# A change to a kernel

A Trainium2 kernel in Tile. Each change is traced through the code before it is run; then its result is given, and at the end why.

## The inputs

From the reference program:

~~~python
D_MODEL = 2048
BATCH = 1
SEQ = 256
DEPTH = 1
DEC_BATCH = 8
DEC_SEQ = 4
PAST_LEN = 2048
PAGE_SIZE = 128
MIX_WIDTH = D_MODEL
ATTN_WIDTH = MIX_WIDTH // 2
HG_WIDTH = MIX_WIDTH - ATTN_WIDTH
QK_DIM = 64
V_DIM = 2 * QK_DIM
ATTN_HEADS = ATTN_WIDTH // V_DIM
ATTN_KV_HEADS = ATTN_HEADS // 2
ATTN_GROUP = ATTN_HEADS // ATTN_KV_HEADS
HG_EXPAND = 128
HG_V_DIM = 128
HG_HEADS = HG_WIDTH // HG_V_DIM
HG_F_DIM = HG_HEADS * HG_EXPAND
Q_COLS = ATTN_HEADS * 2 * QK_DIM
K_COLS = ATTN_KV_HEADS * 2 * QK_DIM
V_COLS = ATTN_KV_HEADS * V_DIM
IN_COLS = Q_COLS + K_COLS + V_COLS + 2 * HG_F_DIM + 2 * HG_WIDTH
Q_BLOCK = 128
HG_CHUNK = 64
N_GROUPS = 4
EXPERTS_PER_GROUP = 4
N_EXPERTS = N_GROUPS * EXPERTS_PER_GROUP
TOP_K_INNER = 2
D_FF_EXPERT = D_MODEL // 4
NORM_EPS = 1e-6
ALIBI_MAX_BIAS = 8.0
kernel_name = "hymba_diffattn_hgrn2_hmoe_step"
~~~

The reference program's inputs, by name, type and shape:

~~~text
x_prompt: float32 [1, 256, 2048]
x_sample: float32 [8, 4, 2048]
cache_k: float32 [1, 160, 128, 4, 128]
cache_v: float32 [1, 160, 128, 4, 128]
state_hgrn: float32 [1, 8, 8, 128, 128]
page_table: int32 [8, 16]
c_prompt: float32 [1, 2048]
c_sample: float32 [8, 2048]
norm1_g: float32 [1, 2048]
norm2_g: float32 [1, 2048]
w_ada: float32 [1, 2048, 12288]
b_ada: float32 [1, 12288]
w_in: float32 [1, 2048, 6144]
q_norm_g: float32 [1, 64]
k_norm_g: float32 [1, 64]
lambda_q1: float32 [1, 64]
lambda_k1: float32 [1, 64]
lambda_q2: float32 [1, 64]
lambda_k2: float32 [1, 64]
subln_g: float32 [1, 128]
hg_lower_bound: float32 [2, 1024]
hg_norm_g: float32 [1, 128]
w_out: float32 [1, 2048, 2048]
w_router_group: float32 [1, 2048, 4]
b_router_group: float32 [1, 4]
w_router_expert: float32 [1, 4, 2048, 4]
b_router_expert: float32 [1, 4, 4]
w_exp_gate: float32 [1, 16, 2048, 512]
w_exp_up: float32 [1, 16, 2048, 512]
w_exp_down: float32 [1, 16, 512, 2048]
~~~

## The kernel

This version passes the check below. Parts that the changes do not touch are left out, as marked.

~~~python
from contextlib import ExitStack
from itertools import islice
import numpy as np
import concourse.bass as bass
import concourse.tile as tile
import concourse.bacc as bacc
from concourse import mybir
from concourse.bass import ds
F32 = mybir.dt.float32
F32R = mybir.dt.float32r
I32 = mybir.dt.int32
U8 = mybir.dt.uint8
# ... lines 13 to 17 left out
KC = 16
NP_TOK = 256
NS_TOK = 32
NT = NP_TOK + NS_TOK
# ... lines 22 to 26 left out
EPS = 1e-6
NEG = 1.0e30
LEVELS = (64, 32, 16, 8, 4, 2, 1)
CAP = 64
# ... lines 31 to 38 stand in the diff
    "attn": {"pm": [7], "acc": [0, 1, 2], "misc": [3, 4, 5, 6]},
    "mid": {"pm": [7], "acc": [0, 1], "misc": [3, 4], "ck": [5], "cl": [6], "cp": [2]},
    "hgrn": {"pm": [7], "acc": [0, 1], "misc": [2, 3], "ck": [5], "cl": [4], "cp": [6]},
    "late": {"pm": [7], "acc": [0, 1, 2], "misc": [3, 4, 5, 6]},
    "out": {"pm": [7], "acc": [0, 1, 2, 3], "misc": [4, 5, 6]},
    "experts": {"acc": [0, 1], "py": [2, 7], "misc": [3, 4, 5, 6]},
# ... lines 45 to 55 left out
H1 = 48
M2 = 8
XR = 1
M3 = 8
# ... lines 60 to 65 stand in the diff
        nonlocal n
        a = np.asarray(a, np.float32).reshape(128, -1)
        cols[name] = (n, n + a.shape[1])
        parts.append(a)
        n += a.shape[1]
    p = np.arange(128)
    put("ident", np.eye(128))
# ... lines 73 to 90 left out
    put("selb", (p[:, None, None] == 32 * np.arange(4)[None, :, None] + 1 + (tok // 4)[None, None, :]))
# ... lines 92 to 99 left out
        same = (p[:, None] // (2 * h)) == (q // (2 * h))
# ... lines 101 to 106 left out
def weave(*streams):
    live = [[g, n, 0] for g, n in streams if n]
    while live:
        s = min(live, key=lambda x: x[2] / x[1])
        try:
            next(s[0])
# ... lines 113 to 115 left out
class Step:
# ... lines 117 to 124 left out
    def c(self, name, rows=128):
        a, b = COLS[name]
        return self.cst[0:rows, a:b]
    def mm(self, out, lhsT, rhs, start, stop):
        self.nc.tensor.matmul(out, lhsT=lhsT, rhs=rhs, start=start, stop=stop)
    def tr(self, out, in_):
        n = in_.shape[0]
        self.nc.tensor.transpose(out, in_, self.ident[0:n, 0:n])
    def copy(self, out, in_):
        self.flip ^= 1
        if self.flip:
            self.nc.scalar.copy(out, in_)
        else:
            self.nc.vector.tensor_copy(out, in_)
    def slab(self, kind, shape):
# ... lines 140 to 143 left out
        n = self.nslab.get(kind, 0)
# ... lines 145 to 154 left out
    def bank(self, kind, name):
        turns = self.banks[kind]
        n = self.nbank.get(kind, 0)
        self.nbank[kind] = n + 1
        return self.ps.tile([128, 512], F32, tag=f"b{turns[n % len(turns)]}", name=name, bufs=1)
    def acc(self, name):
        return self.bank("acc", name)
    def misc(self, name):
        return self.bank("misc", name)
# ... lines 164 to 169 left out
    def start(self, const, small):
# ... lines 171 to 177 left out
        self.ident = self.c("ident")
# ... lines 179 to 189 left out
        self.cT = const.tile([128, KC, 32], F32, name="cT")
        nc.vector.memset(self.cT, 0.0)
        p = self.misc("pc")
        for k in range(KC):
            self.tr(p[:, k * 16:k * 16 + 9], sc[:, k * 128:(k + 1) * 128])
        self.begun = nc.vector.tensor_copy(self.cT[:, :, 0:9], p[:, 0:256].rearrange("p (k r) -> p k r", r=16)[:, :, 0:9]).ins
    def gains(self, const):
        nc, io, small = self.nc, self.io, self.first
        rows = small.tile([51, 128], F32, name="rows")
        nc.gpsimd.dma_start(rows[0:16, :], io["norm1_g"][0].rearrange("(r c) -> r c", c=128))
        nc.gpsimd.dma_start(rows[16:32, :], io["hg_lower_bound"].rearrange("a (r c) -> (a r) c", c=128))
        for i in range(2):
            nc.gpsimd.dma_start(rows[32:33, 64 * i:64 * i + 64], io["q_norm_g"])
        nc.gpsimd.dma_start(rows[33:34, :], io["subln_g"])
        nc.gpsimd.dma_start(rows[34:35, :], io["hg_norm_g"])
        nc.gpsimd.dma_start(rows[35:51, :], io["norm2_g"][0].rearrange("(r c) -> r c", c=128))
# ... lines 206 to 208 left out
        self.tr(p[:, 0:51], rows)
# ... lines 210 to 273 left out
    def norm1(self):
        self.hT = self.mix.tile([128, KC, NT], F32, tag="mixT", name="hT")
        for i in range(3):
            x = self.first.tile([128, 2048], F32, tag="x", name="x", bufs=2)
            xn = self.first.tile([128, 2048], F32, tag="xn", name="xn", bufs=2)
            if i < 2:
                self.x_in(x, i)
                self.norm_rows(x, i, xn)
                for q in range(4):
# ... lines 283 to 286 left out
                    self.copy(self.hT[:, q * 4:q * 4 + 4, i * 128:(i + 1) * 128], p.rearrange("p (k t) -> p k t", k=4))
            else:
# ... lines 289 to 294 left out
                self.copy(self.hT[:, :, 256:288].rearrange("p (k j) t -> p k j t", j=4),
                          p.rearrange("p (k j t) -> p k j t", k=4, j=4))
    def bias(self, out, r, cols, stop):
        self.mm(out, self.ident[0:48, r:r + 1].to_broadcast([48, 32]), self.bada[:, cols], False, stop)
    def ada_quarter(self, q):
# ... lines 300 to 303 left out
        for g in range(2):
            cols = slice(g * 128, g * 128 + 128)
# ... lines 306 to 315 left out
            for j in range(4):
                self.bias(pm[32 * j:32 * j + 32, cols], g * 8 + q * 2 + j // 2, slice(j % 2 * 128, j % 2 * 128 + 128), True)
            nc.scalar.copy(row[:, cols], pm[:, cols])
# ... lines 319 to 321 left out
            out = self.mt[g][:, q * 4:q * 4 + 4, :]
# ... lines 323 to 328 left out
    def ada(self, g):
        nc = self.nc
        row = self.mod.tile([128, 512], F32, name=f"mrow{g}", tag="row3" if g == 3 else "row")
        self.mrow[g] = row
        pm = self.bank("pm", "pm")
        for k in range(KC):
# ... lines 335 to 340 left out
            if k < KC - 1:
                yield
        for h in range(2):
            cols = slice(256 * h, 256 * h + 256)
            for j in range(4):
                self.bias(pm[32 * j:32 * j + 32, cols], g * 8 + 2 * j + h, slice(0, 256), h == 1)
        nc.scalar.copy(row, pm)
        if g < 5:
            self.mt[g] = self.mod.tile([128, KC, 9], F32, name=f"mt{g}")
# ... lines 350 to 352 left out
            out = self.mt[g].rearrange("p (j q) r -> p q j r", q=4)
# ... lines 354 to 361 left out
    def modulated(self):
        self.mt[0], self.mt[1] = (self.first.tile([128, KC, 9], F32, name=f"mt{g}") for g in range(2))
        hi, lo = (self.parts.tile([128, KC, NT], F32R, name=n) for n in ("hhi", "hlo"))
        hs = self.soon.tile([128, KC, NS_TOK], F32, name="hs")
        return hi, lo, hs
    def modulate(self, q, src):
# ... lines 368 to 370 left out
        hi, lo, hs = src
# ... lines 372 to 398 left out
    def by_tokens(self, wname, blk, src, done):
        hi, lo, hs = src
        ps = {}
# ... lines 402 to 464 left out
        for i, (_, _, main) in enumerate(jobs):
# ... lines 466 to 486 left out
    def got_k(self, p0, p1, p2):
# ... lines 488 to 504 left out
        flat = kn[:, 0:2, :].rearrange("p g d -> p (g d)")
# ... lines 506 to 554 left out
    def sample_q(self, blk):
# ... lines 556 to 568 left out
        for k in range(2):
            for m in range(2):
                rows = slice(64 * m, 64 * m + 64)
# ... lines 572 to 578 left out
    def prompt_attention(self, kv, qT, r, s):
        nc = self.nc
        dist = self.c("dist")
        for i in range(2):
# ... lines 583 to 586 left out
            for m in range(2):
                rows = slice(64 * m, 64 * m + 64)
# ... lines 589 to 622 left out
            on = self.wk.tile([128, 2, 128], F32, tag="on", name="on", bufs=1)
# ... lines 624 to 638 left out
    def got_f(self, half):
        def done(j, p):
# ... lines 641 to 648 left out
            if j % 2:
                for q in (j - 1, j):
                    h = half * 4 + q
                    nc.scalar.activation(self.lf[:, q, :], self.lf[:, q, :], AF.Ln, bias=self.lb[:, h:h + 1],
                                         scale=self.oml[:, h:h + 1])
# ... lines 654 to 686 left out
    def intra(self, half, pr):
# ... lines 688 to 693 left out
        hs = slice(pr * 2, pr * 2 + 2)
        G, k, q = (a[:, hs, 0:256] for a in (self.lf, self.hk, self.hq))
        A = self.hg.tile([128, 2, 2, 128], F32, name="A", tag="A", bufs=2)
        nc.gpsimd.memset(A, 0.0)
        self.AT[pr] = A
        flat = A.rearrange("p a c t -> p (a c) t")
# ... lines 700 to 741 left out
    def intra_sample(self, half):
        nc = self.nc
        G, k, q = (a[:, :, 256:288] for a in (self.lf, self.hk, self.hq))
        A = self.hg.tile([128, 128], F32, name="As", tag="As")
# ... lines 746 to 751 left out
        flat = lambda a: a.rearrange("p h t -> p (h t)")
# ... lines 753 to 776 left out
    def got_hi(self, half):
        def done(j, p):
# ... lines 779 to 785 left out
            self.copy(self.hiT[:, j % 2, :], p[:, 0:256])
# ... lines 787 to 793 left out
            self.copy(hi[:, 0:1024].rearrange("p (c h) -> p c h", c=2)[:, :, (j - 1) * 128:(j + 1) * 128],
# ... lines 795 to 799 left out
            self.copy(hi[:, 1024:1152], q[:, 0:128])
            col = lambda h, c=0: slice(c * 512 + h * 128, c * 512 + (h + 1) * 128)
# ... lines 802 to 809 left out
            self.copy(S.rearrange("p h d -> p (h d)"), pS)
# ... lines 811 to 834 left out
    def with_states(self, half, jobs):
        fetch, prep, main = jobs[0]
        def first():
            fetch()
            self.fetching_states = self.fetch_states(half)
            for _ in islice(self.fetching_states, 4 if half else 2):
                pass
        return [(first, prep, main)] + jobs[1:]
    def sample_states(self, half, hiq):
        nc, io = self.nc, self.io
        hs = slice(half * 4, half * 4 + 4)
        cm = self.c("cm")
        o = self.hg.tile([128, 4, 128], F32, name="osum", tag="S")
        for s in range(4):
            if len(self.states) <= s:
                next(self.fetching_states)
# ... lines 851 to 860 left out
            for h in range(4):
                q = slice(32 * h, 32 * h + 32)
# ... lines 863 to 867 left out
            for b in range(2):
                nc.gpsimd.dma_start(io["new_state_sample"][0, s * 2 + b, hs].rearrange("h k v -> k h v"), st[:, b])
        po = self.misc("pos")
# ... lines 871 to 876 left out
        on = self.hg.tile([128, 4, 128], F32, name="on", tag="X", bufs=2)
# ... lines 878 to 885 left out
    def got_hg(self, half):
        def done(j, p):
            nc = self.nc
            g = self.mixT[:, 8 + half * 4 + j, :]
            nc.scalar.activation(g, p, AF.Tanh, scale=0.5)
            nc.vector.scalar_tensor_tensor(g, g, 1.0, p, op0=OP.add, op1=OP.mult)
        return done
    def pages(self, name, who):
# ... lines 894 to 902 left out
        ws = [self.slab("pages", [2, 512]) for _ in range(2)]
# ... lines 904 to 907 left out
    def cache(self):
# ... lines 909 to 930 left out
        def new_values(pr, L):
# ... lines 932 to 934 left out
            self.copy(pT[:, 0:128], t[:, 0:128])
            po = self.bank("cp", "poc")
            for k in range(KV):
                r = slice(32 * k, 32 * k + 32)
                self.mm(po[r, 0:128], pT[r, r], self.vs[r, :], True, True)
            O = self.cc.tile([128, 2, 128], F32, tag="Oc", name="Oc", bufs=1)
            nc.vector.tensor_copy(O, po[:, None, 0:128].to_broadcast([128, 2, 128]))
            return O
        def keys(pr, s, half, pl):
# ... lines 944 to 946 left out
            for par in range(2):
                kT[par] = self.cc.tile([128, KV, 256], F32, tag="kTc", name="kTc", bufs=KTB)
                for k2 in range(2):
# ... lines 950 to 954 left out
                    self.copy(kT[par][:, 2 * k2:2 * k2 + 2, :].rearrange("p k t -> p (k t)"), t)
# ... lines 956 to 965 left out
        def weigh(pr, s, pl):
# ... lines 967 to 973 left out
            nc.scalar.activation(al, m2, AF.Exp, bias=m, scale=-1.0)
# ... lines 975 to 978 left out
        def turn(L):
# ... lines 980 to 983 left out
            self.copy(pT, t)
            return pT, self.bank("cp", "poc")
        def values(pr, s, half, pT, po):
            at = pr * 32 + s * 4 + half * 2
            wv = self.pages("cache_v", (at, at + 16, at + 1, at + 17))
            for i in range(2):
                q = half * 2 + i
                for k in range(KV):
                    r = slice(32 * k, 32 * k + 32)
                    self.mm(po[r, 0:256].rearrange("p (a d) -> p a d", a=2), pT[:, q * 128 + 32 * k:q * 128 + 32 * k + 32],
                            wv[i][:, :, k * 128:(k + 1) * 128], q == 0, q == 3)
        def finish(pr, O):
# ... lines 996 to 1001 left out
            W = self.cc.tile([128, 2, 32], F32, tag="Wc", name="Wc", bufs=2)
            nc.vector.tensor_scalar(W, wsel, cf, None, op0=OP.mult)
            pc = self.bank("cp", "pcc")
            for par in range(2):
                r0 = 64 * (pr % 2) + 32 * par
                self.mm(pc[r0:r0 + 32, 0:128], W[:, par, :], O[:, par, :], True, True)
            r = slice(64 * (pr % 2), 64 * (pr % 2) + 64)
            self.copy(o4[r], pc[r, 0:128])
            if pr % 2:
# ... lines 1011 to 1015 left out
                nc.scalar.activation(self.mixT[:, 0:8, t0:t0 + 16].rearrange("p h (b t) -> p b h t", t=4),
                                     t[:, 0:128].rearrange("p (b h t) -> p b h t", b=4, h=8), AF.Copy, scale=self.subln)
# ... lines 1018 to 1024 left out
        O = new_values(0, Ln)
        for i, (pr, s) in enumerate(items):
# ... lines 1027 to 1043 left out
            nc.vector.scalar_tensor_tensor(O, O, al, po[:, 0:256].rearrange("p (a d) -> p a d", a=2),
                                           op0=OP.mult, op1=OP.add)
            yield
            if s == 3:
                finish(pr, O)
                if nxt:
                    O = new_values(nxt[0], Ln)
            pl = pl2
    def router_weights(self, const):
        nc, io = self.nc, self.io
        wr = const.tile([128, KC, 20], F32, name="wr")
# ... lines 1055 to 1062 left out
            self.tr(p[:, i * 16:(i + 1) * 16], src)
        nc.vector.tensor_copy(wr.rearrange("p k i -> p i k"), p[:, 0:320].rearrange("p (i k) -> p i k", k=16))
        self.wr = wr
        self.br = const.tile([128, 20], F32, name="br")
# ... lines 1067 to 1073 stand in the diff
            p = self.misc("pga")
            self.mm(p, self.ident[:, 32 * k:32 * k + 1].to_broadcast([128, 128]), row, True, True)
            self.copy(t[:, k, :], p)
            yield t
        p = self.misc("pga")
        for k in range(4):
            for j in range(4):
                self.mm(p[32 * j:32 * j + 32, k * 128:(k + 1) * 128], selb[:, k, :], row[:, j * 128:(j + 1) * 128], True, True)
        self.copy(t[:, 4, :], p)
        yield t
    def xs(self, i, cb):
        if i == 2:
            return self.x[4][:, cb * 128:(cb + 1) * 128]
        return self.x[i * 2 + cb // 2][:, cb % 2 * 512:cb % 2 * 512 + 512]
    def gas(self, ga, i, cb):
        return ga[:, cb, :] if i < 2 else ga[:, 4, cb * 128:(cb + 1) * 128]
    def add_gated(self, ga, i, cb, p, eng):
        nc = self.nc
        n = 512 if i < 2 else 128
        t = self.de.tile([128, 512], F32, tag="hAb", name="gt", bufs=2)
        nc.vector.tensor_mul(t[:, 0:n], p, self.gas(ga, i, cb))
        x = self.xs(i, cb)
        eng.tensor_add(x, x, t[:, 0:n])
    def hs(self, i, cb):
        return self.h2[:, i * 2048 + cb * 512:i * 2048 + (cb + 1) * 512] if i < 2 else self.h2[:, 4096 + cb * 128:4224 + cb * 128]
    def out_proj(self):
        nc = self.nc
        src = [self.parts.tile([128, KC, NT], F32R, tag=t, name=n) for t, n in (("hhi", "mhi"), ("hlo", "mlo"))]
        for q in range(4):
            ks = slice(q * 4, q * 4 + 4)
# ... lines 1104 to 1107 left out
    def mixed(self, kc, p):
        nc = self.nc
        ga, A = self.mt[2], self.mt[4]
        cb, k = kc // 4, kc % 4
        if k == 0:
            self.hA = self.de.tile([128, 4, 256], F32, tag="hA", name="hA", bufs=2)
            self.hAs = self.de.tile([128, 4, 32], F32, tag="hAs", name="hAs", bufs=2)
            self.hAb = self.de.tile([128, 4, 128], F32, tag="hAb", name="hAb", bufs=2)
        by_seq = lambda a: a.rearrange("p (b t) -> p b t", t=4)
        bc = lambda m: m[:, kc, 1:9][:, :, None].to_broadcast([128, 8, 4])
        x, xq = self.xT[:, kc, 0:256], self.xT[:, kc, 256:288]
        nc.vector.scalar_tensor_tensor(x, p[:, 0:256], ga[:, kc, 0:1], x, op0=OP.mult, op1=OP.add)
        t = self.de.tile([128, 32], F32, tag="gts", name="gts", bufs=2)
        nc.vector.tensor_mul(by_seq(t), by_seq(p[:, 256:288]), bc(ga))
        nc.vector.tensor_add(xq, xq, t)
        nc.scalar.activation(self.hA[:, k, :], x, AF.Copy, scale=A[:, kc, 0:1])
        nc.vector.tensor_mul(by_seq(self.hAs[:, k, :]), by_seq(xq), bc(A))
        four = lambda a: a[:, None, :].to_broadcast([128, 4, 32])
        nc.gpsimd.tensor_copy(self.hAb[:, k, :].rearrange("p (r t) -> p r t", r=4), four(self.hAs[:, k, :]))
        sq = self.de.tile([128, 384], F32, tag="sq", name="sq2", bufs=2) if kc else self.sqs
        nc.scalar.activation(sq[:, 0:256], x, AF.Square)
        nc.scalar.activation(sq[:, 256:384].rearrange("p (r t) -> p r t", r=4), four(xq), AF.Square)
        if 0 < kc < KC - 1:
            nc.gpsimd.tensor_add(self.sqs, self.sqs, sq)
        self.sql = sq
        if k == 3:
            for i in range(2):
# ... lines 1135 to 1137 left out
                self.copy(self.hs(i, cb), q)
            q = self.misc("pt2")
            self.tr(q[:, 0:128], self.hAs.rearrange("p k t -> p (k t)"))
            self.copy(self.hs(2, cb), q[:, 0:128])
            self.logits(cb)
    def residual(self, ring):
        nc, io = self.nc, self.io
        self.xT = self.de.tile([128, KC, NT], F32, tag="xT", name="xT")
# ... lines 1146 to 1153 left out
        for i, h, s in slabs:
            for q in range(2):
                p = self.misc("pxt")
                for k in range(4):
                    self.tr(p[:, k * 128:(k + 1) * 128], s[:, (q * 4 + k) * 128:(q * 4 + k + 1) * 128])
                k0 = h * 8 + q * 4
                self.copy(self.xT[:, k0:k0 + 4, i * 128:(i + 1) * 128], p.rearrange("p (k t) -> p k t", k=4))
        p = self.misc("pxt")
# ... lines 1162 to 1168 stand in the diff
        self.h2 = self.mix.tile([128, 4608], F32, tag="mixT", name="h2")
    def by_rows(self):
        self.x = [self.ex.tile([128, 1024], F32, tag="x", name="x", bufs=4) for i in range(4)]
        self.x.append(self.ex.tile([128, 512], F32, name="x2"))
        for cb in range(4):
            for i in range(2):
                p = self.misc("pxb")
                for k in range(4):
                    self.tr(p[:, k * 128:(k + 1) * 128], self.xT[:, cb * 4 + k, i * 128:(i + 1) * 128])
                self.copy(self.xs(i, cb), p)
            t = self.ex.tile([128, 4, 32], F32, tag="xq", name="xq", bufs=1)
            self.nc.vector.tensor_copy(t, self.xT[:, cb * 4:cb * 4 + 4, 256:288])
            p = self.misc("pxb")
            self.tr(p[:, 0:128], t.rearrange("p k t -> p (k t)"))
            self.copy(self.xs(2, cb), p[:, 0:128])
            yield
    def router_shift(self):
        p = self.misc("prs")
        for kc in range(KC):
            self.mm(p[0:9, 0:20], self.mt[3][:, kc, :], self.wr[:, kc, :], kc == 0, kc == KC - 1)
        b = self.de.tile([9, 20], F32, name="rs9")
        self.nc.vector.tensor_copy(b, p[0:9, 0:20])
        selb = self.c("selb", 9).rearrange("p (j t) -> p j t", j=4)
        p = self.misc("prs")
        self.mm(p[:, 0:20], self.ident[0:9, 0:1].to_broadcast([9, 128]), b, True, True)
        for j in range(4):
            self.mm(p[32 * j:32 * j + 32, 32:52], selb[:, 0, :], b, True, True)
        self.rb = self.de.tile([128, 2, 20], F32, name="rb")
        for i in range(2):
            self.nc.vector.tensor_add(self.rb[:, i, :], p[:, 32 * i:32 * i + 20], self.br)
    def logits(self, cb):
        nc = self.nc
        pl = self.misc("plg")
        for i in range(3):
            for k in range(4):
                l = self.hA[:, k, i * 128:(i + 1) * 128] if i < 2 else self.hAb[:, k, :]
# ... lines 1205 to 1210 left out
    def norm2(self):
        nc = self.nc
        v = self.de.tile([128, 3], F32, name="v2")
        r = self.r2 = self.de.tile([128, 3], F32, name="r2")
        with self.tc.high_priority(offset=PRIO):
            p = self.misc("pss2")
            for i in range(3):
                for a in (self.sqs, self.sql):
                    self.mm(p[:, i:i + 1], a[:, i * 128:(i + 1) * 128], self.ones[:, 0:1], a is self.sqs, a is self.sql)
            nc.vector.tensor_scalar(v, p[:, 0:3], 1.0 / D, EPS, op0=OP.mult, op1=OP.add)
            nc.gpsimd.tensor_tensor(r, v, self.mhalf[:, 0:3], op=OP.pow)
# ... lines 1222 to 1233 stand in the diff
        lg = self.lg
        grid = lambda a: a.rearrange("p i (g e) -> p i g e", g=4)
        byg = lambda a: a[:, :, :, None].to_broadcast([128, 3, 4, 4])
        bye = lambda a: a[:, :, None, :].to_broadcast([128, 3, 4, 4])
        ltm = self.c("ltm")[:, None, :].to_broadcast([128, 3, 16])
        lgg = lg[:, :, 0:4]
        mx, eq, oh, t16, cnt = tl("mx", 1), tl("eq", 4), tl("oh", 4), tl("t16", 16), tl("cnt", 4)
        nc.vector.tensor_reduce(mx, lgg, axis=AX.X, op=OP.max)
        nc.vector.tensor_tensor(eq, lgg, mx.to_broadcast([128, 3, 4]), op=OP.is_equal)
        nc.vector.tensor_mul(grid(t16), bye(eq), grid(ltm))
        nc.vector.tensor_reduce(cnt, grid(t16), axis=AX.X, op=OP.add)
        nc.vector.scalar_tensor_tensor(oh, cnt, 0.0, eq, op0=OP.is_equal, op1=OP.mult)
        g16, le = tl("g16", 16), tl("le", 4)
        nc.vector.tensor_mul(grid(g16), grid(lg[:, :, 4:20]), byg(oh))
        nc.vector.tensor_reduce(le, g16.rearrange("p i (g e) -> p i e g", g=4), axis=AX.X, op=OP.add)
        a16, b16, rank, sel4, sel = tl("a16", 16), tl("b16", 16), tl("rank", 4), tl("sel4", 4), tl("sel", 16)
# ... lines 1250 to 1255 left out
        nc.vector.tensor_mul(grid(sel), byg(oh), bye(sel4))
        p = self.misc("ppos")
        sel1 = sel[:, 0:1].to_broadcast([128, 2, 16])
        flat = sel.rearrange("p i e -> p (i e)")
        ltri = self.c("ltri")
        self.mm(p[:, 0:16], ltri, sel[:, 0], True, True)
        self.mm(p[:, 16:48], self.ones, sel1, True, False)
        self.mm(p[:, 16:32], ltri, sel[:, 1], False, False)
        self.mm(p[:, 32:48], self.ones, sel[:, 1], False, False)
        self.mm(p[:, 32:48], self.c("ltri4", 32), sel[0:32, 2], False, True)
        self.posm = tl("posm", 16)
        nc.vector.scalar_tensor_tensor(self.posm, p[:, 0:48].rearrange("p (i e) -> p i e", i=3), 1.0, sel,
                                       op0=OP.add, op1=OP.mult)
        nc.vector.tensor_scalar(self.posm, self.posm, -1.0, None, op0=OP.add)
# ... lines 1270 to 1281 left out
        self.comb = tl("comb", 16)
        nc.vector.tensor_mul(grid(self.comb), byg(oh), bye(pe))
        p = self.misc("pmost")
        for i in range(3):
            n = 128 if i < 2 else 32
            self.mm(p[:, 0:16], self.ones[0:n], sel[0:n, i], i == 0, i == 2)
        most = self.de.tile([128, 1], F32, name="most")
# ... lines 1289 to 1309 stand in the diff
            self.tr(p[:, i * 128:i * 128 + n], ohw[0:n, i])
        ohT = self.ex.tile([128, NT], F32, tag="ohT" + sfx, name="ohT", bufs=bufs)
        self.copy(ohT, p[:, 0:NT])
        return ohT
    def gather(self, oh, g, q):
        p = self.misc("pg")
        for k in range(4):
            kc = q * 4 + k
            o = p[:, k * 128:(k + 1) * 128]
            for i in range(2):
# ... lines 1320 to 1326 stand in the diff
        nc.scalar.activation(sa, pa, AF.Silu)
        nc.vector.tensor_mul(sa, sa, pu)
        p = self.misc("pht")
        for k in range(4):
            self.tr(p[:, k * 128:(k + 1) * 128], sa[:, k * 128:(k + 1) * 128])
        hT = self.ex.tile([128, 4, 128], F32, tag="hidT", name="hidT", bufs=2)
        self.copy(hT.rearrange("p k s -> p (k s)"), p)
        return hT
    def scatter(self, py, ohT, ga, cb):
        nc = self.nc
        y = self.ex.tile([128, 512], F32, tag="y", name="y", bufs=2)
        nc.scalar.copy(y, py)
# ... lines 1339 to 1345 stand in the diff
        self.add_gated(ga, 2, cb, p[:, 0:128], nc.vector)
    def fetches(self):
        nc, io = self.nc, self.io
        for pr in range(8):
# ... lines 1350 to 1362 left out
    def fetch(self):
        return self.ahead.pop(0) if self.ahead else next(self.fetching)
    def look_ahead(self, n):
        while len(self.ahead) < n:
# ... lines 1367 to 1382 stand in the diff
        for pr in range(8):
            hp = H[pr]
# ... lines 1385 to 1407 stand in the diff
                    if k % 2 == 0:
# ... lines 1409 to 1424 stand in the diff
        for i in range(2):
# ... lines 1426 to 1432 stand in the diff
        with tc.If(rv > CAP):
            e = self.ex.tile([128, 1], F32, name="ecount", tag="ecount")
            nc.vector.memset(e, 0.0)
            with tc.For_i(0, 16, 1) as ei:
                one = self.ex.tile([128, 16], F32, name="one", tag="one")
                nc.vector.tensor_scalar(one, self.c("iota")[:, 0:16], e, None, op0=OP.is_equal)
                pick = []
                for nm, src in (("pe1", self.posm), ("ce1", self.comb)):
                    t = self.ex.tile([128, 3, 16], F32, name=nm + "t", tag=nm + "t")
                    v = self.ex.tile([128, 3, 1], F32, name=nm, tag=nm)
                    nc.vector.tensor_mul(t, src, one[:, None, :].to_broadcast([128, 3, 16]))
                    nc.vector.tensor_reduce(v, t, axis=AX.X, op=OP.add)
                    pick.append(v)
# ... lines 1446 to 1461 stand in the diff
                    hT = self.hidden(pa, pu)
# ... lines 1463 to 1469 stand in the diff
                        self.scatter(py, ohT, ga, cb)
                nc.vector.tensor_scalar(e, e, 1.0, None, op0=OP.add)
def chain(*gens):
    for g in gens:
        yield from g
def body(tc, nc, io, stop=None):
    s = Step(tc, io)
    s.mrow, s.mt = {}, {}
# ... lines 1478 to 1483 left out
    with pool("const") as const, pool("ring0", bufs=R0) as r0, pool("ring1", bufs=R1) as r1, \
            pool("ring2", bufs=R2) as r2, pool("mod") as s.mod, pool("small") as s.small, pool("mix") as s.mix, \
            pool("ps", space=PSUM) as s.ps:
        r0, r1, r2 = (r0, "w0"), (r1, "w1"), (r2, "w2")
        rings = [r0] * R0 + [r1] * R1 + [r2] * R2
# ... lines 1489 to 1491 left out
        held = ExitStack()
# ... lines 1493 to 1497 left out
        with pool("first") as s.first:
            s.use("start", ada=[r1] * R1 + [r2] * R2 + [r0] * R0)
# ... lines 1500 to 1506 left out
            for _ in islice(first, 8):
                pass
            s.gains(const)
            for _ in first:
                pass
            for q in range(1, 4):
                s.modulate(q - 1, src)
                if q == 1:
                    s.use("early", ada=[r1] * R1 + [r2] * R2)
# ... lines 1516 to 1530 left out
        with pool("keep") as s.keep, pool("hga") as s.hga, pool("cc") as s.cc:
            s.use("attn", pages=[r1])
            s.mixT = s.mix.tile([128, KC, NT], F32, tag="mixT", name="mixT")
            cache, mods = s.cache(), chain(s.ada(2), s.ada(3), s.ada(4), s.ada(5))
            with pool("att") as s.att, pool("wk") as s.wk:
                weave((early, 20), some(mods, M0))
                s.use("mid", ada=[r2])
                weave((s.run(heads(0, "f")), 8), some(mods, M1), some(cache, C1))
            soon.close()
            with pool("hg") as s.hg:
                rest = s.run(heads(0, ORDER[0][1:]) + heads(1, ORDER[1]))
                s.use("hgrn", pages=[r1] * R1 + [r2] * R2)
                weave(some(rest, H1), (cache, 64 - C1))
                s.use("late", ada=[r2] * R2 + [r1] * R1)
# ... lines 1545 to 1552 left out
        with pool("de") as s.de, pool("ring3", bufs=R3) as r3:
            s.residual((r3, "w3"))
            weave((out, 25), some(mods, M4))
            s.use("out", exp=[(r3, "w3")] * R3 + [r0] * R0)
            s.fetching, s.ahead = s.fetches(), []
            s.look_ahead(R3 + R0)
            held.close()
# ... lines 1560 to 1566 stand in the diff
                s.once = [(s.ex, "x")] * 4 if XR else []
                s.look_ahead(R3 + R4 + len(rings) + len(s.once))
                s.experts()
_INS = ["x_prompt", "x_sample", "cache_k", "cache_v", "state_hgrn", "page_table", "c_prompt", "c_sample",
        "norm1_g", "norm2_g", "w_ada", "b_ada", "w_in", "q_norm_g", "k_norm_g", "lambda_q1", "lambda_k1",
# ... lines 1572 to 1576 left out
def kernel(**inputs):
# ... lines 1578 to 1587 left out
    return tuple(r.results[0][n] for n, _ in _OUTS)
~~~

## The check

Each version is built for the chip and then run in the instruction-level simulator with its race detector on. The run must end, and the outputs must be finite and agree with the reference within bounds. A version can fail by a data race, a semaphore race, a deadlock, NaN or inf, wrong values, a read of memory that it has not written, or a refusal by the build. The simulator fills memory that was never written with NaN and refuses most reads of bytes that still belong to an earlier tile. Tile gives a tile its slot at its first write; tiles of one tag take their slots in the order in which the code first writes them, while other ready work may be reordered; a deadlock over slots is found when the kernel is built.

## Change 1, to the kernel above

~~~diff
--- before.py
+++ after.py
@@ -31,8 +31,8 @@
 R0 = 3
 R1 = 5
 R2 = 2
-R3 = 5
-R4 = 3
+R3 = 7
+R4 = 1
 BANKS = {
     "start": {"pm": [7], "misc": [2, 3, 4, 5, 6]},
     "early": {"pm": [7], "acc": [0, 1, 2, 3], "p2": [4, 5], "misc": [6]},
@@ -60,6 +60,7 @@
 M4 = 8
 AHEAD_PREP = 1
 AHEAD = 14
+CROWDED = 4
 def _tables():
     cols, parts, n = {}, [], 0
     def put(name, a):
@@ -1067,7 +1068,7 @@
         nc.gpsimd.dma_start(self.br[:, 0:4], io["b_router_group"].to_broadcast([128, 4]))
         nc.gpsimd.dma_start(self.br[:, 4:20], io["b_router_expert"].rearrange("a g e -> a (g e)").to_broadcast([128, 16]))
     def token_rows(self, g):
-        t = self.de.tile([128, 5, 512], F32, tag="rows", name=f"rows{g}")
+        t = self.ex.tile([128, 5, 512], F32, name=f"rows{g}")
         row = self.mrow[g]
         selb = self.c("selb").rearrange("p (j t) -> p j t", j=4)
         for k in range(4):
@@ -1162,7 +1163,16 @@
         for k in range(4):
             self.tr(p[:, k * 128:(k + 1) * 128], t[:, k * 128:(k + 1) * 128])
         self.copy(self.xT[:, :, 256:288].rearrange("p (k j) t -> p k j t", j=4), p.rearrange("p (k j t) -> p k j t", k=4, j=4))
-        *_, self.sh = self.token_rows(3)
+        sel = self.de.tile([128, 4, 32], F32, name="sel")
+        nc.vector.tensor_sub(sel, self.c("selb").rearrange("p (k t) -> p k t", k=4),
+                             self.ident[:, 0:128:32][:, :, None].to_broadcast([128, 4, 32]))
+        self.dsh = self.de.tile([128, 512], F32, name="dsh")
+        p = self.misc("pga")
+        for k in range(4):
+            for j in range(4):
+                self.mm(p[32 * j:32 * j + 32, k * 128:(k + 1) * 128], sel[:, k, :], self.mrow[3][:, j * 128:(j + 1) * 128],
+                        True, True)
+        self.copy(self.dsh, p)
         self.router_shift()
         self.sqs = self.de.tile([128, 384], F32, name="sqs")
         self.lg = self.de.tile([128, 3, 20], F32, name="lg")
@@ -1222,12 +1232,9 @@
         for i in range(3):
             nc.vector.scalar_tensor_tensor(self.lg[:, i, :], self.lg[:, i, :], r[:, i:i + 1], self.rb[:, i // 2, :],
                                            op0=OP.mult, op1=OP.add)
-    def shifted(self):
-        for cb in range(4):
-            for i in range(3):
-                h = self.hs(i, cb)
-                self.nc.scalar.activation(h, h, AF.Copy, scale=self.r2[:, i:i + 1])
-                self.nc.gpsimd.tensor_add(h, h, self.gas(self.sh, i, cb))
+        h = self.h2[:, 4096:4608]
+        nc.scalar.activation(h, h, AF.Copy, scale=r[:, 2:3])
+        nc.gpsimd.tensor_add(h, h, self.dsh)
     def route(self):
         nc = self.nc
         tl = lambda name, *s: self.de.tile([128, 3] + list(s), F32, name=name)
@@ -1289,21 +1296,20 @@
         nc.vector.tensor_reduce(most, p[:, 0:16], axis=AX.X, op=OP.max)
         self.mosti = self.de.tile([128, 1], I32, name="mosti")
         nc.vector.tensor_copy(self.mosti, most)
-    def onehot(self, pos, ne, w):
+    def onehot(self, pos, comb, ne, w):
         nc = self.nc
         oh = self.de.tile([128, 7, ne, w], F32, tag="hA", name="oh", bufs=2)
+        ohw = self.ex.tile([128, 3, ne, w], F32, tag="ohw", name="ohw", bufs=1)
         full = [128, 3, ne, w]
         nc.vector.tensor_tensor(oh[:, 0:3], self.c("iota")[:, None, None, 0:w].to_broadcast(full),
                                 pos[:, :, :, None].to_broadcast(full), op=OP.is_equal)
-        oh = oh.rearrange("p i e w -> p i (e w)")
-        nc.vector.tensor_mul(oh[:, 3:7], oh[:, 2:3].to_broadcast([128, 4, 128]),
+        flat = oh.rearrange("p i e w -> p i (e w)")
+        nc.vector.tensor_mul(flat[:, 3:7], flat[:, 2:3].to_broadcast([128, 4, 128]),
                              self.c("quad")[:, :, None].to_broadcast([128, 4, 128]))
-        return oh
-    def onehot_t(self, oh, comb, ne, w, sfx="", bufs=2):
-        nc = self.nc
-        ohw = self.ex.tile([128, 3, 128], F32, tag="ohw", name="ohw", bufs=1)
-        v = lambda a: a.rearrange("p i (e w) -> p i e w", e=ne)
-        nc.vector.tensor_mul(v(ohw), v(oh[:, 0:3]), comb[:, :, :, None].to_broadcast([128, 3, ne, w]))
+        nc.vector.tensor_mul(ohw, oh[:, 0:3], comb[:, :, :, None].to_broadcast(full))
+        nc.vector.tensor_mul(flat[:, 0:2], flat[:, 0:2], self.r2[:, 0:2][:, :, None].to_broadcast([128, 2, 128]))
+        return flat, ohw.rearrange("p i e w -> p i (e w)")
+    def onehot_t(self, ohw, sfx="", bufs=2):
         p = self.misc("pohw")
         for i in range(3):
             n = 128 if i < 2 else 32
@@ -1320,7 +1326,8 @@
                 c0 = i * 2048 + kc * 128
                 self.mm(o, self.h2[:, c0:c0 + 128], oh[:, i, :], i == 0, False)
             self.mm(o, self.h2[:, 4096 + q * 128:4096 + (q + 1) * 128], oh[:, 3 + k, :], False, True)
-        self.copy(g, p.rearrange("p (k s) -> p k s", k=4))
+        self.nc.vector.tensor_add(g, p.rearrange("p (k s) -> p k s", k=4),
+                                  self.mt[3][:, q * 4:q * 4 + 4, 0:1].to_broadcast([128, 4, 128]))
     def hidden(self, pa, pu):
         nc = self.nc
         sa = self.ex.tile([128, 512], F32, tag="sa", name="sa", bufs=1)
@@ -1339,7 +1346,7 @@
         for i in range(2):
             p = self.misc("psc")
             self.mm(p, ohT[:, i * 128:(i + 1) * 128], y, True, True)
-            self.add_gated(ga, i, cb, p, (nc.vector, nc.gpsimd)[i])
+            self.add_gated(ga, i, cb, p, nc.gpsimd if i == 1 and cb < 3 else nc.vector)
         p = self.misc("psc")
         for j in range(4):
             self.mm(p[32 * j:32 * j + 32, 0:128], ohT[:, 256:288], y[:, j * 128:(j + 1) * 128], True, True)
@@ -1367,16 +1374,15 @@
             self.ahead.append(next(self.fetching))
     def experts(self):
         nc, io = self.nc, self.io
-        H, O = [None] * 9, [None] * 9
+        H, O, W = [None] * 8, [None] * 8, [None] * 8
         def pick(pr):
             es = slice(2 * pr, 2 * pr + 2)
-            O[pr] = self.onehot(self.posm[:, :, es], 2, CAP)
-            H[pr] = (self.ex, self.de)[pr % 2].tile([128, KC, 128], F32, tag=("hp", "xT")[pr % 2], name="hp")
+            O[pr], W[pr] = self.onehot(self.posm[:, :, es], self.comb[:, :, es], 2, CAP)
+            H[pr] = self.ex.tile([128, KC, 128], F32, tag="hp", name="hp")
         def rows(pr, q):
             self.gather(O[pr], H[pr][:, q * 4:q * 4 + 4, :], q)
         def weights(pr):
-            es = slice(2 * pr, 2 * pr + 2)
-            O[pr] = self.onehot_t(O[pr], self.comb[:, :, es], 2, CAP)
+            W[pr] = self.onehot_t(W[pr])
         halves = (slice(0, 64), slice(64, 128))
         pick(0)
         back, gates = self.by_rows(), self.token_rows(5)
@@ -1385,23 +1391,24 @@
             pa, pu = self.acc("pa"), self.acc("pu")
             for ps in (pa, pu):
                 for s in range(8):
-                    if pr == 0 and s % 2 == 0:
-                        if ps is pa:
-                            rows(0, s // 2)
-                        else:
-                            next(back)
+                    if ps is pa:
+                        for q in {0: (0, 1), 2: (2,), 4: (3,)}.get(s, ()):
+                            rows(pr, q)
+                    elif pr == 0 and s % 2 == 0:
+                        next(back)
                     ws = [self.fetch(), self.fetch()]
                     for k in range(2):
                         kc = s * 2 + k
                         for e, r in enumerate(halves):
                             self.mm(ps[r, :], hp[:, kc, r], ws[e][:, k, :], kc == 0, kc == KC - 1)
-                if pr == 0 and ps is pu:
-                    weights(0)
+            weights(pr)
             hT = self.hidden(pa, pu)
             if pr == 0:
                 *_, ga = gates
-            if pr < 7:
+            if pr < 7 and pr != CROWDED:
                 pick(pr + 1)
+            elif pr == 7:
+                self.look_ahead(16)
             for cb in range(4):
                 py = self.bank("py", "py")
                 for k in range(4):
@@ -1409,16 +1416,13 @@
                         ws = [self.fetch(), self.fetch()]
                     for e, r in enumerate(halves):
                         self.mm(py[r, :], hT[:, k, r], ws[e][:, k % 2, :], k == 0, k == 3)
-                self.scatter(py, O[pr], ga, cb)
-                if pr < 7:
-                    rows(pr + 1, cb)
-                else:
+                self.scatter(py, W[pr], ga, cb)
+                if pr == 7:
                     self.store(cb)
-            if pr < 7:
-                weights(pr + 1)
-            if pr == 0:
+            if pr == CROWDED:
                 self.look_ahead(AHEAD)
                 self.crowded(ga)
+                pick(pr + 1)
     def store(self, cb):
         nc, io = self.nc, self.io
         cs = slice(cb * 512, (cb + 1) * 512)
@@ -1426,7 +1430,7 @@
             (nc.sync, nc.scalar)[i].dma_start(io["y_prompt"][0, i * 128:(i + 1) * 128, cs], self.xs(i, cb))
         v = io["y_sample"].rearrange("b t (k j c) -> (b t) k j c", j=4, c=128)
         for j in range(4):
-            (nc.sync, nc.gpsimd)[j % 2].dma_start(v[:, cb, j, :], self.xs(2, cb)[32 * j:32 * j + 32])
+            (nc.sync, nc.scalar)[j % 2].dma_start(v[:, cb, j, :], self.xs(2, cb)[32 * j:32 * j + 32])
     def crowded(self, ga):
         tc, nc, io = self.tc, self.nc, self.io
         rv = nc.values_load(self.mosti[0:1, 0:1], min_val=0, max_val=NT)
@@ -1446,16 +1450,16 @@
                 for base in (CAP, CAP + 128):
                     pos = self.ex.tile([128, 3, 1], F32, name="posb", tag="posb")
                     nc.vector.tensor_scalar(pos, pick[0], float(base), None, op0=OP.subtract)
-                    oh = self.onehot(pos, 1, 128)
-                    ohT = self.onehot_t(oh, pick[1], 1, 128, "x", 1)
+                    oh, ohw = self.onehot(pos, pick[1], 1, 128)
+                    ohT = self.onehot_t(ohw, "x", 1)
                     pa, pu = self.acc("pa"), self.acc("pu")
                     for q in range(4):
-                        hp = self.ex.tile([128, 4, 128], F32, tag="hpx", name="hpx")
+                        hp = self.ex.tile([128, 4, 128], F32, tag="sa", name="hpx", bufs=1)
                         self.gather(oh, hp, q)
                         for k in range(4):
                             kc = q * 4 + k
                             for nm, ps in (("w_exp_gate", pa), ("w_exp_up", pu)):
-                                w = self.ex.tile([128, 512], F32, tag="wx", name="wx")
+                                w = self.de.tile([128, 512], F32, tag="hAb", name="wx", bufs=2)
                                 nc.sync.dma_start(w, io[nm][0, ds(ei, 1), kc * 128:(kc + 1) * 128, :]
                                                   .rearrange("o p c -> p (o c)"))
                                 self.mm(ps, hp[:, k, :], w, kc == 0, kc == KC - 1)
@@ -1463,7 +1467,7 @@
                     for cb in range(4):
                         py = self.bank("py", "py")
                         for k in range(4):
-                            w = self.ex.tile([128, 512], F32, tag="wx", name="wx")
+                            w = self.de.tile([128, 512], F32, tag="hAb", name="wx", bufs=2)
                             nc.sync.dma_start(w, io["w_exp_down"][0, ds(ei, 1), k * 128:(k + 1) * 128,
                                                                  cb * 512:(cb + 1) * 512].rearrange("o p c -> p (o c)"))
                             self.mm(py, hT[:, k, :], w, k == 0, k == 3)
@@ -1560,7 +1564,6 @@
             with pool("ex", "right") as s.ex, pool("ring4", "right", R4) as r4:
                 s.norm2()
                 s.route()
-                s.shifted()
                 for _ in mods:
                     pass
                 s.use("experts", exp=[(r4, "w4")] * R4 + [r1] * R1 + [r2] * R2 + [(r3, "w3")] * R3 + [r0] * R0)
~~~

### Trace

1. Hunks in order.
- `R3 = 7`, `R4 = 1`: slots of tags w3 and w4. `CROWDED = 4` is new.
- `token_rows`: tile moves from tag "rows" in `de` to `rows5` in `ex`.
- `residual`: `token_rows(3)` becomes `sel` and `dsh` in `de` plus one misc bank.
- `norm2`/`shifted`: only the sample columns 4096:4608 of `h2` are scaled and shifted.
- `onehot`/`onehot_t`: `ohw` is now written in `onehot`, and `r2` is folded into `flat[:, 0:2]`.
- `gather`: adds `mt[3][..., 0:1]` on VectorE.
- `scatter`: engine of the prompt add.
- `experts`: all `hp` in one `ex` tag, rows gathered in their own turn, `weights(pr)` after `pu`, `crowded` at pr 4, `look_ahead(16)` at pr 7.
- `store`: two of four sample stores move to the scalar queue.
- `crowded`: `hpx` on tag "sa", `wx` on `de` tag "hAb". The call of `shifted` goes.

2. Is the algebra of the shift kept? Previously prompt row t was `h*r + shift_prompt` and a sample row was `h*r + shift_sample`. `selb[:, k, :]` selects partition 32k+1+t//4, and `self.ident[:, 0:128:32]` has its one at partition 32k. The product of `sel[:, k, :]` with `mrow[3]` is therefore sample shift minus prompt shift. Output rows 32j..32j+31, columns k*128.., take `mrow[3][:, j*128:...]`, the layout of slot 4 of the old `token_rows`. `h2` at 4096+cb*128 has that layout, as `gas` for i=2 shows. `gather` then adds `mt[3][:, kc, 0]` to every slot: prompt slots get the prompt shift, sample slots get dsh plus it. `mt[3]` is already read as the shift in `router_shift`. Empty slots hold the shift rather than zero, but their `ohT` row is zero and the values stay finite. Nothing is lost.

3. Where does `r2` go? `flat[:, 0:2]` has token as partition and i as row tile; `self.r2[:, 0:2][:, :, None]` scales each token's one by its own r. The order matters: `ohw = oh[:, 0:3] * comb` is written before the scaling, so the scatter weights stay clean. `flat[:, 3:7]` derives from row 2, which is not scaled, while the sample `h2` was scaled by `r[:, 2:3]` in `norm2`. Each row is scaled once.

4. Shapes. For pick: pos and comb are [128,3,2] views, `full` = [128,3,2,64], `ohw` [128,3,2,64], flattened to [128,3,128]; `ohw[0:n, i]` is [n,128]. For crowded: [128,3,1], `full` = [128,3,1,128], and `pick[1]` is the `ce1` vector. Both fit the transpose into columns i*128.

5. Operands. The add in `gather` reads one PSUM tensor and one SBUF broadcast, within the single PSUM input that the Trainium skill allows a VectorE instruction. The `tensor_sub` in `residual` reads two SBUF tensors both from partition 0, so the two-quadrant hang does not arise. The GpSimd add in `norm2` touches `h2` and `dsh`, both SBUF. The four matmul groups per k write different quadrants with start and stop true; clearing bits leaves data, and nothing accumulates afterward.

6. Are the names defined in time? `nc` is set at the head of `residual`; `mrow[3]` was read at the same point before. `dsh` is written there and read in `norm2`, which runs later. `self.ex` in `token_rows` is evaluated only when the generator is first advanced, at `*_, ga = gates` in pr 0, with `ex` open. No printed line still reads `self.sh`.

7. Do the rows arrive ahead of their use? At s=0 q 0 and 1 are gathered, at s=2 q 2, at s=4 q 3. The matmuls use kc 2s and 2s+1: s=0..1 need q0, s=2..3 q1, s=4..5 q2, s=6..7 q3. For pr 0, 4 and 7 alike each quarter precedes its reader. In pass `pu` no row is rewritten.

8. Slots of `hp`. H[pr+1] is first written at s=0 of pr+1; all readers of H[pr] are matmuls of pr, earlier in code. Even one slot suffices.

9. Could single-buffered `ohw` deadlock? Order: pick(0), weights(0), pick(1), weights(1) and so on. At pr 4: weights(4), no pick, `crowded` with its own `onehot`/`onehot_t` pairs, then pick(5). The guard `pr != CROWDED` leaves no live `ohw` across the If. O[4] in "hA" has its last read in the pa pass, so that tag is free as well. pick(5) fills O[5] before pr 5.

10. Tags in `crowded`. `hpx` in "sa" is 4*128 = 512 floats, the size of `sa`; four quarters are written and read in turn, then `hidden` writes `sa` after the last. `wx` shares two "hAb" slots with `gt`: four w each consumed by a matmul, then three `gt` each consumed by an add, then the next cb. No tile waits on a later one. `sa` of pr 4 was consumed by `hidden` before.

11. Rings. The total is 3+5+2+7+1 = 18, as before. The first look-ahead is 10 (7+3), the second 22 = 8+10+4; the earlier numbers were 8 and 22. The lines of `slab` and `use` are left out, so the position of the four "x" slabs is not printed. If they come right after the ten, they are fetches 10..13, consumed inside pass `pa` (16 fetches), before `back` writes x. If last, fetches 18..21 are consumed at s=1 and s=2 of `pu`; the copy to x[0] at s=0 waits for a matmul at s=1. PE reaches that matmul after three transposes into misc banks of which there are four, so it is not blocked. x[1] and x[3] come at s=4.

12. `look_ahead(16)` at pr 7: per pr, 16+16 fetches for pa and pu and 4*2*2 = 16 for down, 48 in all. After pu of pr 7 the queue is empty (the 14 from pr 4 are used in pr 5) and 16 remain out of 384, so the generator is not overrun. Sixteen slabs fit 18 slots whose previous readers are earlier matmuls.

13. Does `crowded` at pr 4 still come before the stores and after x exists? x is filled in pr 0, stores run in pr 7, and additions commute. `mosti` and `posm` persist in `de`. The changed engine in `scatter` and `store` is ordered by Tile's tracking of the x tiles.

14. Space. Left: rows −10 KiB, dsh +2, sel +0.5, two slabs +8: about +0.5 KiB. Right: rows5 +10, two slabs −8, hpx and wx at least −4: down. The absolute total cannot be formed from the printed lines. If tags follow names, `sel` also shares its slot with route's `sel`, whose writes come after the matmuls that read the first one; that only orders them.

15. Weighing. No fault was found. The riskiest new access is the single `ohw` slot across the crowded block, closed by `if pr < 7 and pr != CROWDED` together with the late `pick(pr + 1)`. What remains open is the half KiB beside the output projection and the hidden `slab` lines. The forecast is that the version should pass.

Verdict before the run: it passes the check (chance of passing: 84 in 100).

### Result

The version passed the check.

## Why change 1 passed

A near version deadlocked:

~~~text
DeadlockException: Deadlock detected!
Tile oh_13327 (needed by I-13300, BassTileConditionalBlock from kernel.py::1430) is waiting for a slot of tag 'hA' of pool 'de' (bufs=2); only 1 of that tag's slots is held (by oh_13106), but this control-flow block can't start until as many are free as its body uses.
Tile w_14054 (needed by I-14055, InstDMACopy from kernel.py::1354) is waiting for a slot of tag 'w4' of pool 'ring4' (bufs=3); all of that tag's slots are held by w_13258, w_13260, w_13262.
[cut]
~~~

From that version to this one (the hunks that bear on the fault; 8 others are left out):

~~~diff
--- before.py
+++ after.py
@@ -61,4 +61,5 @@
 AHEAD_PREP = 1
 AHEAD = 14
+CROWDED = 4
 def _tables():
     cols, parts, n = {}, [], 0
@@ -1290,19 +1297,18 @@
         self.mosti = self.de.tile([128, 1], I32, name="mosti")
         nc.vector.tensor_copy(self.mosti, most)
-    def onehot(self, pos, ne, w):
+    def onehot(self, pos, comb, ne, w):
         nc = self.nc
         oh = self.de.tile([128, 7, ne, w], F32, tag="hA", name="oh", bufs=2)
+        ohw = self.ex.tile([128, 3, ne, w], F32, tag="ohw", name="ohw", bufs=1)
         full = [128, 3, ne, w]
         nc.vector.tensor_tensor(oh[:, 0:3], self.c("iota")[:, None, None, 0:w].to_broadcast(full),
                                 pos[:, :, :, None].to_broadcast(full), op=OP.is_equal)
-        oh = oh.rearrange("p i e w -> p i (e w)")
-        nc.vector.tensor_mul(oh[:, 3:7], oh[:, 2:3].to_broadcast([128, 4, 128]),
+        flat = oh.rearrange("p i e w -> p i (e w)")
+        nc.vector.tensor_mul(flat[:, 3:7], flat[:, 2:3].to_broadcast([128, 4, 128]),
                              self.c("quad")[:, :, None].to_broadcast([128, 4, 128]))
-        return oh
-    def onehot_t(self, oh, comb, ne, w, sfx="", bufs=2):
-        nc = self.nc
-        ohw = self.ex.tile([128, 3, 128], F32, tag="ohw", name="ohw", bufs=1)
-        v = lambda a: a.rearrange("p i (e w) -> p i e w", e=ne)
-        nc.vector.tensor_mul(v(ohw), v(oh[:, 0:3]), comb[:, :, :, None].to_broadcast([128, 3, ne, w]))
+        nc.vector.tensor_mul(ohw, oh[:, 0:3], comb[:, :, :, None].to_broadcast(full))
+        nc.vector.tensor_mul(flat[:, 0:2], flat[:, 0:2], self.r2[:, 0:2][:, :, None].to_broadcast([128, 2, 128]))
+        return flat, ohw.rearrange("p i e w -> p i (e w)")
+    def onehot_t(self, ohw, sfx="", bufs=2):
         p = self.misc("pohw")
         for i in range(3):
@@ -1368,14 +1375,13 @@
     def experts(self):
         nc, io = self.nc, self.io
-        H, O = [None] * 9, [None] * 9
+        H, O, W = [None] * 8, [None] * 8, [None] * 8
         def pick(pr):
             es = slice(2 * pr, 2 * pr + 2)
-            O[pr] = self.onehot(self.posm[:, :, es], 2, CAP)
+            O[pr], W[pr] = self.onehot(self.posm[:, :, es], self.comb[:, :, es], 2, CAP)
             H[pr] = self.ex.tile([128, KC, 128], F32, tag="hp", name="hp")
         def rows(pr, q):
             self.gather(O[pr], H[pr][:, q * 4:q * 4 + 4, :], q)
         def weights(pr):
-            es = slice(2 * pr, 2 * pr + 2)
-            O[pr] = self.onehot_t(O[pr], self.comb[:, :, es], 2, CAP)
+            W[pr] = self.onehot_t(W[pr])
         halves = (slice(0, 64), slice(64, 128))
         pick(0)
@@ -1400,7 +1406,7 @@
             if pr == 0:
                 *_, ga = gates
-            if pr < 7:
+            if pr < 7 and pr != CROWDED:
                 pick(pr + 1)
-            else:
+            elif pr == 7:
                 self.look_ahead(16)
             for cb in range(4):
@@ -1411,10 +1417,11 @@
                     for e, r in enumerate(halves):
                         self.mm(py[r, :], hT[:, k, r], ws[e][:, k % 2, :], k == 0, k == 3)
-                self.scatter(py, O[pr], ga, cb)
+                self.scatter(py, W[pr], ga, cb)
                 if pr == 7:
                     self.store(cb)
-            if pr == 0:
+            if pr == CROWDED:
                 self.look_ahead(AHEAD)
                 self.crowded(ga)
+                pick(pr + 1)
     def store(self, cb):
         nc, io = self.nc, self.io
~~~

The break could most easily come at the runtime `tc.If(rv > CAP)`. Its body calls `onehot` twice, and each call takes an `hA` slot with `bufs=2`. The rule comes from the message: a control-flow block "can't start until as many are free as its body uses".

The near version ran `pick(pr + 1)` before the down pass at every pr below 7, then called `self.crowded(ga)` at `pr == 0`. The held `oh_13106` is likely the one-hot of `pick(1)`. Its readers, the gathers at pr 1 and then `onehot_t` in `weights(1)`, come in code after the block. The block therefore waited for a slot that later work had to release. The `w4` line, with all three slots of `ring4` held, looks like a consequence: slabs fetched ahead whose readers also come later.

In the new code `if pr < 7 and pr != CROWDED` skips that pick, and `pick(pr + 1)` follows `self.crowded(ga)`. O[4] was last read in the `pa` pass and W[4] was replaced by its transpose in `weights(4)`, so neither `hA` nor the single `ohw` slot is held across the block. The kernel before the change had the early pick too, but `rows(pr + 1, cb)` and `weights(pr + 1)` stood before `crowded`. Whether the guard alone, with the block still at pr 0, would pass is not run.

On a chip. No chip run of this version is shown, and a pass in the simulator leaves that open.

The trace in hindsight. The forecast was right. Step 9 decided it: no pick before the block at pr 4, and O[4] and `ohw` already released. It did not have the message's rule on free slots, but its accounting meets it.

Step 11 is false in "after three transposes into misc banks": one `next(back)` issues 4 + 4 + 1 = 9 transposes into three banks. For the case that the x slabs come last, its bank count also stops at s=0, without following the banks of the second `next(back)` at s=2. That step rests on the left-out `slab` and `use` lines; step 14 forms no space total. The pass settles both doubts for the build: space sufficed and no slot cycle was found.

To carry over. When a gather moves past a runtime conditional block, check which tiles picked early still await readers after the block, and whether they hold slots of a tag from which the body takes slots for its own new tiles.
